# A change to a kernel

A Trainium2 kernel in raw Bass. Each change is traced through the code before it is run; then its result is given, and at the end why.

## The inputs

From the reference program:

~~~python
D_MODEL = 2048
BATCH = 1
SEQ = 256
DEPTH = 1
ATT_HEAD_DIM = 128
ATT_HEADS_PER_GROUP = 8
DILATION_GROUPS = ((128, 1), (512, 4), (2048, 16))
N_ATT_GROUPS = len(DILATION_GROUPS)
ATT_GROUP_WIDTH = ATT_HEADS_PER_GROUP * ATT_HEAD_DIM
ROPE_DIM = ATT_HEAD_DIM // 4
ROPE_THETA = 500000.0
ATT_BLOCK = 128
RET_HEADS = 8
RET_QK_DIM = D_MODEL // 16
RET_V_DIM = 2 * RET_QK_DIM
RET_CHUNK = 128
RET_ROT_BASE = 10000.0
N_EXPERT_GROUPS = 4
EXPERTS_PER_GROUP = 8
N_EXPERTS = N_EXPERT_GROUPS * EXPERTS_PER_GROUP
TOP_K = 2
EXPERT_HIDDEN = D_MODEL // 4
MOE_BLOCK = 128
ALPHA = (2.0 * DEPTH) ** 0.25
BETA = (8.0 * DEPTH) ** -0.25
LN_EPS = 1e-5
NEG_INF = -1e30
IN_SPLITS = (N_ATT_GROUPS * ATT_GROUP_WIDTH,) * 3 + (RET_HEADS * RET_QK_DIM,) * 2 + (RET_HEADS * RET_V_DIM,) * 2 + (D_MODEL,) * 2
IN_WIDTH = sum(IN_SPLITS)
kernel_name = "hybrid_dilated_attn_retention_hmoe_deepnorm"
_drawn_inputs = setup_inputs
def setup_inputs(seed: int = 0) -> dict:
    key = jax.random.key(seed)
    ks = jax.random.split(key, 17)
    f32 = jnp.float32
    L, D = DEPTH, D_MODEL
    nrm = lambda k, shape, scale: jax.random.normal(k, shape, f32) * scale
    return {
        "x": nrm(ks[0], (BATCH, SEQ, D), 1.0),
        "positions": jnp.broadcast_to(jnp.arange(SEQ, dtype=jnp.int32), (BATCH, SEQ)),
        "w_in": nrm(ks[1], (L, D, IN_WIDTH), D ** -0.5),
        "w_branch_attn": nrm(ks[2], (L, ATT_GROUP_WIDTH, D), ATT_GROUP_WIDTH ** -0.5),
        "w_branch_ret": nrm(ks[3], (L, RET_HEADS * RET_V_DIM, D), (RET_HEADS * RET_V_DIM) ** -0.5),
        "w_out": nrm(ks[4], (L, D, D), BETA * D ** -0.5),
        "ln1_scale": 1.0 + nrm(ks[5], (L, D), 0.02),
        "ln1_bias": nrm(ks[6], (L, D), 0.02),
        "w_group_router": nrm(ks[7], (L, D, N_EXPERT_GROUPS), D ** -0.5),
        "b_group_router": nrm(ks[8], (L, N_EXPERT_GROUPS), 0.01),
        "w_expert_router": nrm(ks[9], (L, N_EXPERT_GROUPS, D, EXPERTS_PER_GROUP), D ** -0.5),
        "b_expert_router": nrm(ks[10], (L, N_EXPERT_GROUPS, EXPERTS_PER_GROUP), 0.01),
        "w_expert_gate": nrm(ks[11], (L, N_EXPERTS, D, EXPERT_HIDDEN), D ** -0.5),
        "w_expert_up": nrm(ks[12], (L, N_EXPERTS, D, EXPERT_HIDDEN), D ** -0.5),
        "w_expert_down": nrm(ks[13], (L, N_EXPERTS, EXPERT_HIDDEN, D), BETA * EXPERT_HIDDEN ** -0.5),
        "ln2_scale": 1.0 + nrm(ks[14], (L, D), 0.02),
        "ln2_bias": nrm(ks[15], (L, D), 0.02),
    }
def setup_inputs(seed=0):
    import zlib
    import numpy as np
    out = dict(_drawn_inputs(seed))
    spreads = {}
    factors = {'b_group_router': 18.636, 'b_expert_router': 8.0, 'ln2_scale': 7.768, 'ln2_bias': 7.664}
    for name, (base, spread) in spreads.items():
        noise = np.random.default_rng([zlib.crc32(name.encode()), seed]).standard_normal(out[name].shape)
        drawn = base * np.exp(spread * noise) if base else spread * noise
        out[name] = __import__('jax').numpy.asarray(drawn.astype(out[name].dtype))
    for name, factor in factors.items():
        out[name] = (out[name] * factor).astype(out[name].dtype)
    return out
~~~

## The kernel

This version passes the check below. Parts that the changes do not touch are left out, as marked.

~~~python
import math
from contextlib import ExitStack
import numpy as np
import concourse.bass as bass
from concourse import mybir
F32 = mybir.dt.float32
F32R = mybir.dt.float32r
I32 = mybir.dt.int32
U32 = mybir.dt.uint32
ALU = mybir.AluOpType
ACT = mybir.ActivationFunctionType
AX_X = mybir.AxisListType.X
P = 128
SEQ = 256
TOK = SEQ // P
D = 2048
KD = D // P
CH = 512
# ... lines 19 to 21 left out
HEADS = 8
HH = HEADS // 2
# ... lines 24 to 28 left out
NE, NGRP, EPG = 32, 4, 8
HID = 512
KH = HID // P
ROWS = 32
QD = P // ROWS
QC = D // QD
ASSIGN = SEQ * 2
MORE = ASSIGN // ROWS
ALPHA = 2.0 ** 0.25
LN_EPS = 1e-5
# ... lines 39 to 46 left out
CHUNKS = (
# ... lines 48 to 94 left out
KQ = 8
UNITS = 6
GU = 4
KB2 = KH // (UNITS - GU)
QS = KD // KQ
# ... lines 100 to 102 left out
PAIRS = 4
def place(kind, e):
    return 3 * e + (-1, 0, 4)[kind]
ORDER = sorted((place(kind, e), kind, e) for e in range(2 * PAIRS) for kind in range(3))
# ... lines 107 to 116 stand in the diff
WR_LOADS = 1 + NGRP + 2 * 2 + 2
Z_TURN = {11: 0, 18: 1, 26: 2}
Z_COPY = {n + 2: j for n, j in Z_TURN.items()}
Z_LOGIT = {n + 4: j for n, j in Z_TURN.items()}
# ... lines 121 to 128 stand in the diff
NI = ROT_A + ROT_R
C_FIRST = C_INV + NI
C_TRI = C_FIRST
C_QS = C_TRI + P
C_KS = C_QS + 2 * TOK * HH
C_MASK = C_KS + 2 * TOK * HH
C_END = C_MASK + KEYS
R_IOTA = 0
R_U = R_IOTA + ASSIGN
R_ONE = R_U + P
R_E = R_ONE + P
R_P = R_E + NE
R_ROW = R_P + 1
R_ID = R_ROW + 1
R_END = R_ID + P
def constants():
    t = np.arange(P)
    first = np.zeros((P, C_END), np.float32)
    col = C_MASK
# ... lines 148 to 177 left out
def build(nc, x, positions, w_in, w_branch_attn, w_branch_ret, w_out, ln1_scale, ln1_bias,
# ... lines 179 to 182 left out
    def at(name, kb, shape, dtype=F32):
        return nc.alloc_sbuf_tensor_at(name, [P, *shape], dtype, offset=base + int(kb * KB) // 32 * 32)
# ... lines 185 to 200 left out
    OT = at("OT", 156, [HEADS, SEQ])
    RT = at("RT", 164, [2 * HEADS, SEQ])
    NAT = at("NAT", 180, [TOK, CH])
# ... lines 204 to 209 left out
    ON = at("ON", 203.2, [TOK, DH])
# ... lines 211 to 231 left out
    RH = at("RH", 0, [2 * HEADS, SEQ], F32R)
    RL = at("RL", 16, [2 * HEADS, SEQ], F32R)
    OH = at("OH", 132, [HEADS, SEQ], F32R)
    OL = at("OL", 140, [HEADS, SEQ], F32R)
# ... lines 236 to 240 left out
    W = [at(f"W{q}", kb, [2, 8 * CH]) for q, kb in enumerate((112, 48, 144, 80))]
# ... lines 242 to 244 left out
    ZACC = at("ZACC", 0, [TOK, D])
    WT0 = [at(f"WT0_{c}", kb, [8 * CH]) for c, kb in enumerate((0, 24))]
    RC = at("RC", 196, [R_END])
# ... lines 248 to 255 left out
    SEL = at("SEL", 200.5, [TOK, ROWS])
# ... lines 257 to 267 left out
    NHF = at("NHF", 202.75, [TOK])
# ... lines 269 to 291 left out
    LATER = at("LATER", 41, [2, TOK, NE])
    AC = small("AC", [TOK, NE])
    CUM = small("CUM", [TOK, NE])
# ... lines 295 to 309 left out
    TG = at("TG", 24, [HID])
    SG = at("SG", 26, [HID])
    HB = at("HB", 28, [HID])
    HT = at("HT", 30, [KH, ROWS])
    GB = at("GB", 20, [HID])
    UB = at("UB", 22, [HID])
    YH = at("YH", 32, [QC], F32R)
    YL = at("YL", 34, [QC], F32R)
# ... lines 318 to 346 stand in the diff
    PST, PNS = 0, NE
    def sem(name):
        return ctx.enter_context(nc.semaphore(name))
# ... lines 350 to 378 left out
    g_max, g_exp, v_diff, v_exp, assigned, counted, val_ready, row_done, table_ready = (
        sem("g_max"), sem("g_exp"), sem("v_diff"), sem("v_exp"), sem("assigned"), sem("counted"),
        sem("val_ready"), sem("row_done"), sem("table_ready"))
    sel_ready, gathered, xg_stored, xe_turned, xe_stored = (sem("sel_ready"), sem("gathered"), sem("xg_stored"),
                                                            sem("xe_turned"), sem("xe_stored"))
    members, ranked, xe_first = sem("members"), sem("ranked"), sem("xe_first")
    w_landed = [[sem(f"w_landed{q}_{c}") for c in range(2)] for q in range(PAIRS)]
    gu_used, d_used, w_ready = sem("gu_used"), sem("d_used"), sem("w_ready")
    odd_copied, h_summed = sem("odd_copied"), sem("h_summed")
    tanh_done, h_ready, h_turned, ht_ready = sem("tanh_done"), sem("h_ready"), sem("h_turned"), sem("ht_ready")
# ... lines 389 to 404 stand in the diff
    w_o_k = w_out.rearrange("l (k p) n -> p (l k) n", p=P)
    gate_w = w_expert_gate.rearrange("l e (j p k) h -> p (l e) j (k h)", p=P, k=KQ)
    up_w = w_expert_up.rearrange("l e (j p k) h -> p (l e) j (k h)", p=P, k=KQ)
    whole_down = w_expert_down.rearrange("l e (p k) d -> p (l e) (k d)", p=P)
    down_w = w_expert_down.rearrange("l e (p u b) d -> p (l e) u (b d)", u=UNITS - GU, b=KB2)
    def turn_index(kind, a, t=0):
# ... lines 411 to 444 left out
    GU_BANK, HT_BANK, Y_BANK, XE_BANK, SPREAD = 0, 1, 2, 3, 4
    def gu_bank(item):
        return 6 if isinstance(item, int) and item == 0 else GU_BANK
    def xe_bank(item):
        return SPREAD + 1 if isinstance(item, int) and item == 1 else XE_BANK
    def xg(item):
# ... lines 451 to 460 stand in the diff
        def load_x(q):
            if q == 0:
                for part, done in ((0, x_first), (1, x_landed[0])):
                    cols = slice(part * SEQ, (part + 1) * SEQ)
                    sp.dma_start(XN[:, :, cols], x_rows[:, :, cols]).then_inc(done, 16)
# ... lines 466 to 499 left out
        def load_down(item, k):
            q = place(2, k) % PAIRS
            sp.wait_ge(gu_used, item * GU + 2 * GU)
            sp.dma_start(W[q][:].rearrange("p u n -> p (u n)"), whole_down[:, bass.ds(item, 1), :]
                         .rearrange("p e d -> p (e d)")).then_inc(w_landed[q][0], 16)
# ... lines 505 to 573 left out
        for v, row in ((ln1_scale, 0), (ln1_bias, KD)):
            sp.dma_start(LN1R[row:row + KD], v.rearrange("l (r n) -> (l r) n", n=P)).then_inc(s1_landed, 16)
        q = place(1, 1) % PAIRS
        for part in range(4):
# ... lines 578 to 587 left out
        sp.wait_ge(gu_used, 2 * GU)
        for c in range(2):
            load_block(1, 2, 2, c)
        load_down(1, 1)
# ... lines 592 to 620 stand in the diff
                with sp.If(i < n_more):
                    sp.wait_ge(d_used, i * 2 + (NE + 1) * 2)
                    expert = sp.value_load(ITAB[0:1, bass.ds(i, 1)], min_val=0, max_val=NE - 1)
                    for kind in range(2):
                        for c in range(2):
                            sp.dma_start(W[MORE_PAIRS[kind]][:, c], (gate_w, up_w)[c][:, bass.ds(expert, 1), kind, :]
# ... lines 627 to 639 stand in the diff
        pe.sem_inc(gu_used, GU)
        pe.sem_inc(d_used, UNITS - GU)
# ... lines 642 to 795 left out
        rid = RC[:, R_ID:R_ID + P]
# ... lines 797 to 884 left out
        def turn_rows(item):
            pe.wait_ge(xg_stored, item + 1)
            for k in range(KD // QD):
# ... lines 888 to 898 stand in the diff
            for m in range(2):
                if apart:
# ... lines 901 to 906 stand in the diff
                    pe.wait_ge(w_landed[pair_q][1], item * 8 + (16 * loads_until(q, k4, (0, 1)) - 8 * k4))
            for j in range(KQ):
                k = KQ * q + j
                odd = j % 2
                if by_place and j < KQ - 1:
                    pe.wait_ge(xe_first, item * (KQ - 1) + j + 1)
                elif by_place:
                    pe.wait_ge(xe_stored, item * QS + 1)
                for m in range(2):
                    c0 = (2 * odd + m) * ROWS
                    w, at_j = WT0[m] if apart else W[pair_q][:, m], j
                    if isinstance(item, int) and item == 1 and q == 1 and m == 0:
                        w, at_j = (W11, j) if j < 2 else (w, j - 2)
                    mm = pe.matmul(PS[c0:c0 + ROWS, gu_bank(item)], rows[:, k, 0:ROWS],
                                   w[:, at_j * HID:(at_j + 1) * HID], start=k < 2, stop=k >= KD - 2)
                if gathered_between is not None and j % 2 and j < KQ - 1:
                    mm.then_inc(gu_part, 1)
                    if j == 3:
                        gather(gathered_between)
                    elif j == 5:
                        turn_rows(gathered_between)
            mm.then_inc(gu_used, 2)
# ... lines 929 to 936 left out
        def turn_hidden_more(item):
            pe.wait_ge(h_ready, item + 1)
            for b in range(KH):
                mm = pe.matmul(PS[:, HT_BANK, b * ROWS:(b + 1) * ROWS],
                               HB[0:ROWS].rearrange("p (c b) -> p b c", b=KH)[:, b],
# ... lines 942 to 948 stand in the diff
                    if not first:
                        pe.wait_ge(y_dve, item)
                if halves:
                    if b % KB2 == 0:
                        pe.wait_ge(w_landed[pair_q][b // KB2], 16 * ALL_LOADS[pair_q][b // KB2])
                elif b == 0 and more:
                    pe.wait_ge(w_landed[pair_q][0], item * 16 + 16 * (ALL_LOADS[pair_q][0] + 1 - NE))
                elif b == 0:
                    pe.wait_ge(w_landed[pair_q][0], item * 12 + (16 * loads_until(2, k4, (0, 1, 2)) - 12 * k4))
                if first and b == KB2:
# ... lines 959 to 965 stand in the diff
        def down_last():
            item = NE - 1
            pe.wait_ge(ht_ready, item + 1)
            for b in range(KH):
                u = b // KB2
                if b == 0:
                    pe.wait_ge(w_landed[LAST_PAIR][0], 16 * ALL_LOADS[LAST_PAIR][0])
# ... lines 973 to 1015 stand in the diff
            if j == 1:
                pe.wait_ge(table_ready, 1)
            if j < 2:
                pe.wait_ge(s1_landed, 32)
            else:
                pe.wait_ge(based, j - 1)
            for v in range(2):
                for r in range(QD):
                    row = v * KD + j * QD + r
                    mm = pe.matmul(PS[:, norm_bank(j) + v, r * P:(r + 1) * P],
# ... lines 1026 to 1031 stand in the diff
        count_rows()
        pe.wait_ge(sel_ready, 2 * TOK)
        gate_up(0, 0, 0, take(0), gathered_between=1)
# ... lines 1035 to 1044 left out
        down(0, 0, range(KH), first=True)
# ... lines 1046 to 1080 left out
        for i in range(NE - 7, NE - 4):
            ahead(i, i % PAIRS)
            pe.wait_ge(h_ready, i + 3)
# ... lines 1084 to 1122 stand in the diff
                    gather(i + NE)
                    turn_rows(i + NE)
                    for q in range(QS):
                        gate_up(i + NE, 0, q, take(0), more=True)
                    turn_hidden_more(i + NE)
                    down(i + NE, 0, range(KH), more=True)
# ... lines 1129 to 1158 stand in the diff
        act.sem_inc(sums_read, 1)
        act.sem_inc(turn_read, 1)
# ... lines 1161 to 1312 left out
        def rows_scaled(item, buf):
            first = isinstance(item, int) and item < 2
            act.wait_ge(xe_turned, item + 1)
            for j in range(QS):
                for k in range(KQ):
                    if first and j == 0 and k:
                        last.then_inc(xe_first, 1)
                    at_k = KQ * j + k
                    c0 = at_k % 4 * P + at_k // 4 * ROWS
# ... lines 1322 to 1338 stand in the diff
            odd_copy(item + 1)
# ... lines 1340 to 1349 left out
        with act.Fori(0, NE // 2 - 2) as i:
            ahead(2 * i + 1, 1)
# ... lines 1352 to 1385 stand in the diff
                    rows_scaled(i + NE, 0)
                    odd_copy(i + NE)
# ... lines 1388 to 1400 stand in the diff
        def angles(part):
            if part == 0:
# ... lines 1403 to 1791 left out
        def hidden(item):
            dve.wait_ge(odd_copied, item + 1)
            dve.tensor_tensor(GSUM_H[0:ROWS], PS[0:ROWS, gu_bank(item)], GB[0:ROWS], ALU.add)
            dve.tensor_tensor(USUM_H[0:ROWS], PS[ROWS:2 * ROWS, gu_bank(item)], UB[0:ROWS],
                              ALU.add).then_inc(h_summed, 1)
            dve.wait_ge(tanh_done, item + 1)
            dve.scalar_tensor_tensor(SG[0:ROWS], TG[0:ROWS], 1.0, GSUM_H[0:ROWS], ALU.add, ALU.mult)
# ... lines 1799 to 1805 stand in the diff
            dve.tensor_scalar(HIT[:].rearrange("p n t -> p (n t)"), YPR[:], PBASE[:, 0:1], None, ALU.is_equal)
            dve.drain()
# ... lines 1808 to 1842 stand in the diff
            for t in range(TOK):
                dve.scalar_tensor_tensor(ZACC[:, t, cols], ZN[:, t, cols], ALPHA, PS[:, norm_bank(j)], ALU.mult, ALU.mult)
# ... lines 1845 to 1852 left out
        for f, rows in enumerate((YPR, WTR)):
# ... lines 1854 to 1882 left out
        row_weights(NE - 3)
# ... lines 1884 to 1909 stand in the diff
                    hidden(i + NE)
# ... lines 1911 to 1913 left out
                    for t in range(TOK):
# ... lines 1915 to 1951 stand in the diff
        pool.drain()
        def rstd(var, tmp, dst, half_neg, wait, value, done):
            pool.wait_ge(wait, value)
            pool.tensor_tensor(tmp, var, EPS[:, 0:tmp.shape[1]], ALU.add)
            pool.drain()
            pool.tensor_tensor(dst, tmp, half_neg, ALU.pow).then_inc(done, 1)
# ... lines 1958 to 1960 left out
        pool.wait_ge(ln_stats, 1)
# ... lines 1962 to 1972 stand in the diff
        "w_expert_up", "w_expert_down", "ln2_scale", "ln2_bias"]
# ... lines 1974 to 1980 left out
    first, route = constants()
# ... lines 1982 to 1989 left out
~~~

## The check

Each version is built for the chip and then run in the instruction-level simulator with its race detector on. The run must end, and the outputs must be finite and agree with the reference within bounds. A version can fail by a data race, a semaphore race, a deadlock, NaN or inf, wrong values, a read of memory that it has not written, or a refusal by the build. The simulator fills memory that was never written with NaN and refuses most reads of bytes that still belong to an earlier tile.

## Change 1, to the kernel above

~~~diff
--- before.py
+++ after.py
@@ -107,10 +107,11 @@
 def loads_until(kind, k, parts):
     at = place(kind, k)
     return sum(1 for p, kd, _ in ORDER if p <= at and p % PAIRS == at % PAIRS and kd in parts)
-LAST_PAIR = place(2, NE - 3) % PAIRS
+LAST_PLACES = {(2, NE - 2): 0, (0, NE - 1): 1, (1, NE - 1): 2, (2, NE - 1): 3}
+LAST_PAIR = LAST_PLACES[2, NE - 1]
 MORE_PAIRS = (1, 2, 3)
 ALL_LOADS = [[sum(1 for e in range(NE) for kind in range(3)
-                  if (LAST_PAIR if (kind, e) == (2, NE - 1) else place(kind, e) % PAIRS) == q
+                  if LAST_PLACES.get((kind, e), place(kind, e) % PAIRS) == q
                   and (c == 0 or kind < 2 or e >= NE - 2)) for c in range(2)] for q in range(PAIRS)]
 EARLY = {14: (2, 0, 0), 30: (0, 0, 0)}
 ROUTER_AT = (3, 4, 5, 6, 7, 8, 9)
@@ -121,8 +122,6 @@
 CC_AT = 16
 FILL = 5
 LATE = {12: (0, 0, 1), 15: (2, 0, 1), 18: (0, 1, 0), 21: (0, 1, 1)}
-PIECES = [(0, 0, 2 * CH, 1, 0), (0, 2 * CH, 2 * CH, 0, 2), (1, 2 * CH, CH, 2, 0), (1, 3 * CH, CH, 3, 0),
-          (1, 0, CH, 0, 3), (1, CH, CH, 0, 4)]
 KEYS = NG * P + NG * SEQ
 C_ID = 0
 C_INV = C_ID + P
@@ -318,29 +317,33 @@
     GSUM_H = at("GSUM_H", 36, [HID])
     USUM_H = at("USUM_H", 38, [HID])
     LN1R = at("LN1R", 201.5, [P])
-    S2B = at("S2B", 112, [D])
-    B2B = at("B2B", 120, [D])
     DIAG = at("DIAG", 40, [2, 2 * TOK, P])
     HIT = at("HIT", 40, [2, SEQ])
     HITW = at("HITW", 42, [2, SEQ])
     GS = at("GS", 31, [SEQ], F32R)
     YPR = at("YPR", 176, [2 * SEQ])
     WTR = at("WTR", 178, [2 * SEQ])
-    BS2 = at("BS2", 199.75, [4, 6])
+    BS2 = at("BS2", 199.75, [TOK, 4, 6])
     MV2 = at("MV2", 200, [TOK, 2])
     VE2 = at("VE2", 200.1, [TOK])
     RSTD2 = at("RSTD2", 200.2, [TOK])
     PBASE = at("PBASE", 200.3, [1])
     WROW = at("WROW", 200.4, [1])
-    WROWL = at("WROWL", 200.44, [1])
-    GSL = at("GSL", 44, [SEQ], F32R)
-    HTL = at("HTL", 45, [KH, ROWS])
-    YHL = at("YHL", 16, [QC], F32R)
-    YLL = at("YLL", 18, [QC], F32R)
-    JUNK = at("JUNK", 128, [D])
-    ZC = [at("ZC0", 136, [D]), at("ZC1", 16, [D])]
-    RDIAG = at("RDIAG", 40, [TOK, P])
-    SUMS = at("SUMS", 201.6, [TOK, 4])
+    LN2R = at("LN2R", 201.5, [P])
+    OB = at("OB", 112, [TOK, D])
+    LNC = at("LNC", 128, [2, QC])
+    LZ = at("LZ", 132, [QC])
+    WHALF = at("WHALF", 136, [1])
+    TOKV = at("TOKV", 136.1, [TOK])
+    SLOT = at("SLOT", 136.2, [1])
+    IDX = at("IDX", 136.3, [1], I32)
+    BS3 = at("BS3", 136.4, [6])
+    MV3 = at("MV3", 136.5, [2])
+    VE3 = at("VE3", 136.6, [1])
+    RSTD3 = at("RSTD3", 136.7, [1])
+    JOIN = at("JOIN", 137, [P])
+    BSX = at("BSX", 138, [QD, 6])
+    OWN = at("OWN", 138.2, [QD, 6])
     PS = ctx.enter_context(nc.psum_tensor("PS", [P, 8, CH], F32))
     S0, S1, S2, TB = 4, 5, 6, 7
     PL = 2 * P
@@ -389,16 +392,18 @@
     y_act, y_dve, g_ready, spread, added = (sem("y_act"), sem("y_dve"), sem("g_ready"),
                                             sem("spread"), sem("added"))
     t_landed = [sem(f"t_landed{c}") for c in range(2)]
-    s1_landed, s2_landed, s1_spread, based, c_rstd, rows_done, stored = (
-        sem("s1_landed"), sem("s2_landed"), sem("s1_spread"), sem("based"), sem("c_rstd"),
-        sem("rows_done"), sem("stored"))
-    a_steps, a_mean, a_stats, d_stats, last_landed = (
-        sem("a_steps"), sem("a_mean"), sem("a_stats"), sem("d_stats"), sem("last_landed"))
-    z_saved, z_more, z_again = sem("z_saved"), sem("z_more"), sem("z_again")
-    centred, rdiag_ready, rows_summed, rows_act = (sem("centred"), sem("rdiag_ready"), sem("rows_summed"),
-                                                   sem("rows_act"))
+    s1_landed, s2_landed, s1_spread, based = (sem("s1_landed"), sem("s2_landed"), sem("s1_spread"), sem("based"))
+    last_landed, s2_spread, d_stats, c_rstd, normed, stored = (
+        sem("last_landed"), sem("s2_spread"), sem("d_stats"), sem("c_rstd"), sem("normed"), sem("stored"))
+    half_weight, slots_ready, slots_summed, idx_ready = (
+        sem("half_weight"), sem("slots_ready"), sem("slots_summed"), sem("idx_ready"))
+    lnc_ready, last_summed, part_stats, joined, last_var, last_rstd, last_done, last_stored = (
+        sem("lnc_ready"), sem("last_summed"), sem("part_stats"), sem("joined"), sem("last_var"),
+        sem("last_rstd"), sem("last_done"), sem("last_stored"))
+    again, z_more = sem("again"), sem("z_more")
     x_rows = x.rearrange("b (t p) d -> p (b t) d", p=P)
     out_rows = out.rearrange("b (t p) d -> p (b t) d", p=P)
+    out_slots = out.rearrange("b s (q c) -> (b s q) c", c=QC)
     w_in_k = w_in.rearrange("l (k p) n -> p (l k) n", p=P)
     w_a_k = w_branch_attn.rearrange("l (k p) n -> p (l k) n", p=P)
     w_r_k = w_branch_ret.rearrange("l (k p) n -> p (l k) n", p=P)
@@ -451,10 +456,6 @@
         return (XG0, XG1)[item] if isinstance(item, int) and item < 2 else XG
     def norm_bank(j):
         return SPREAD + 2 * (j % 2)
-    def y_bank(last):
-        return GU_BANK if last else Y_BANK
-    def last_bank(t, n):
-        return SPREAD + 2 * n if t == 0 else 2 - 2 * n
     block = ctx.enter_context(nc.Block())
     @block.sync
     def _(sp):
@@ -592,29 +593,42 @@
         load_first(3, 3)
         load_second(3, 3)
         load_down(2, 2)
+        sp.wait_ge(table_ready, 1)
+        sp.wait_ge(s1_spread, 4)
+        for v, row in ((ln2_scale, 0), (ln2_bias, KD)):
+            sp.dma_start(LN2R[row:row + KD], v.rearrange("l (r n) -> (l r) n", n=P)).then_inc(s2_landed, 16)
         with sp.Fori(1, NE // PAIRS - 1) as i:
             for k in range(PAIRS):
                 load_first(i * PAIRS + k, k)
                 load_second(i * PAIRS + k, k)
                 load_down(i * PAIRS + (k - 1), (k - 1) % PAIRS)
-        for e in range(NE - PAIRS, NE):
+        for e in range(NE - PAIRS, NE - 1):
             load_first(e, e % PAIRS)
             load_second(e, e % PAIRS)
-            if e < NE - 1:
-                load_down(e - 1, (e - 1) % PAIRS)
+            load_down(e - 1, (e - 1) % PAIRS)
+        def load_last(kind, e, c):
+            q = LAST_PLACES[kind, e]
+            src = down_w[:, e, c, :] if kind == 2 else (gate_w, up_w)[c][:, e, kind, :]
+            sp.dma_start(W[q][:, c], src).then_inc(w_landed[q][c], 16)
+        sp.wait_ge(d_used, (NE - 2) * 2)
+        for c in range(2):
+            load_last(2, NE - 2, c)
+        sp.wait_ge(gu_used, (NE - 1) * GU + 2)
+        for c in range(2):
+            load_last(0, NE - 1, c)
         sp.wait_ge(gu_used, NE * GU)
-        for u in range(2):
-            q = place(2, NE - 2) % PAIRS
-            sp.dma_start(W[q][:, u], down_w[:, NE - 2, u, :]).then_inc(w_landed[q][u], 16)
+        for c in range(2):
+            load_last(1, NE - 1, c)
         sp.wait_ge(d_used, (NE - 1) * 2)
-        sp.dma_start(W[LAST_PAIR][:, 0], down_w[:, NE - 1, 0, :]).then_inc(w_landed[LAST_PAIR][0], 16)
+        load_last(2, NE - 1, 0)
         for b in range(KB2):
             sp.dma_start(W[LAST_PAIR][:, 1, b * D:(b + 1) * D],
                          down_w[:, NE - 1, 1, b * D:(b + 1) * D]).then_inc((w_landed[LAST_PAIR][1], last_landed)[b], 16)
-        sp.wait_ge(gu_used, NE * GU + 2)
-        sp.dma_start(S2B[:], ln2_scale.broadcast_to((P, D))).then_inc(s2_landed, 16)
-        sp.dma_start(B2B[:], ln2_bias.broadcast_to((P, D))).then_inc(s2_landed, 16)
-        sp.wait_ge(table_ready, 1)
+        def store_rows(run):
+            sp.wait_ge(normed, 4 * run + 4)
+            for t in range(TOK):
+                sp.dma_start(out_rows[:, t], OB[:, t]).then_inc(stored, 16)
+        store_rows(0)
         n_more = sp.value_load(ITAB[0:1, MORE:MORE + 1], min_val=0, max_val=MORE)
         with sp.If(n_more > 0):
             with sp.Fori(0, MORE) as i:
@@ -627,13 +641,11 @@
                                          .rearrange("p e n -> p (e n)")).then_inc(w_landed[MORE_PAIRS[kind]][c], 16)
                     sp.dma_start(W[MORE_PAIRS[2]][:].rearrange("p u n -> p (u n)"), whole_down[:, bass.ds(expert, 1), :]
                                  .rearrange("p e d -> p (e d)")).then_inc(w_landed[MORE_PAIRS[2]][0], 16)
-        for t, c0, width, by_dve, by_act in PIECES:
-            if by_dve:
-                sp.wait_ge(rows_done, by_dve)
-            else:
-                sp.wait_ge(rows_act, by_act)
-            sp.dma_start(out_rows[:, t, c0:c0 + width], ZACC[:, t, c0:c0 + width]).then_inc(stored, 16)
-        sp.wait_ge(stored, 16 * len(PIECES))
+            sp.wait_ge(last_stored, 16)
+            store_rows(1)
+            sp.wait_ge(stored, 2 * 16 * TOK)
+        sp.wait_ge(stored, 16 * TOK)
+        sp.wait_ge(last_stored, 16)
     @block.tensor
     def _(pe):
         ident = CST[:, C_ID:C_ID + P]
@@ -888,11 +900,11 @@
                 mm = pe.transpose(PS[:, xe_bank(item), k * P:(k + 1) * P],
                                   xg(item)[:].rearrange("p (c k) -> p k c", c=P)[:, k], rid)
             mm.then_inc(xe_turned, 1)
-        def gate_up(item, k4, q, rows, more=False, gathered_between=None):
+        def gate_up(item, k4, q, rows, more=False, gathered_between=None, last=False):
             by_place = isinstance(item, int) and item < 2 and q == 0
             if not by_place:
                 pe.wait_ge(xe_stored, item * QS + (q + 1))
-            pair_q = MORE_PAIRS[q] if more else place(q, k4) % PAIRS
+            pair_q = MORE_PAIRS[q] if more else LAST_PLACES[q, item] if last else place(q, k4) % PAIRS
             apart = isinstance(item, int) and item == 0 and q == 1
             if isinstance(item, int) and item == 1 and q == 1:
                 pe.wait_ge(part_landed, 16 * 6)
@@ -901,6 +913,8 @@
                     pe.wait_ge(t_landed[m], 16 * 3)
                 elif more:
                     pe.wait_ge(w_landed[pair_q][m], item * 16 + 16 * (ALL_LOADS[pair_q][m] + 1 - NE))
+                elif last:
+                    pe.wait_ge(w_landed[pair_q][m], 16 * ALL_LOADS[pair_q][m])
                 elif m == 0:
                     pe.wait_ge(w_landed[pair_q][0], item * 12 + (16 * loads_until(q, k4, (0, 1, 2)) - 12 * k4))
                 else:
@@ -942,7 +956,7 @@
                                RC[0:ROWS, R_ID:R_ID + ROWS], start=True, stop=True)
             mm.then_inc(h_turned, 1)
         def down(item, k4, blocks, first=False, halves=False, more=False):
-            pair_q = MORE_PAIRS[2] if more else place(2, k4) % PAIRS
+            pair_q = MORE_PAIRS[2] if more else LAST_PLACES[2, item] if halves else place(2, k4) % PAIRS
             for b in blocks:
                 if b == 0:
                     pe.wait_ge(ht_ready, item + 1)
@@ -959,7 +973,7 @@
                     pe.wait_ge(w_landed[pair_q][1], 16)
                 for m in range(QD):
                     col = (b % KB2) * D + m * QC
-                    mm = pe.matmul(PS[m * ROWS:(m + 1) * ROWS, y_bank(False)], HT[:, b],
+                    mm = pe.matmul(PS[m * ROWS:(m + 1) * ROWS, Y_BANK], HT[:, b],
                                    W[pair_q][:, b // KB2, col:col + QC], start=b == 0, stop=b == KH - 1)
                 if b % KB2 == KB2 - 1:
                     mm.then_inc(d_used, 1)
@@ -973,43 +987,53 @@
                 elif b == KB2:
                     pe.wait_ge(w_landed[LAST_PAIR][1], 16 * ALL_LOADS[LAST_PAIR][1])
                 elif b == KH - 1:
-                    pe.wait_ge(y_dve, NE - 1)
-                    keep_rows(1, 0, 0)
                     pe.wait_ge(last_landed, 16)
                 for m in range(QD):
                     col = (b % KB2) * D + m * QC
-                    mm = pe.matmul(PS[m * ROWS:(m + 1) * ROWS, y_bank(True)], HTL[:, b],
-                                   W[LAST_PAIR][:, u, col:col + QC], start=b == 0, stop=b == KH - 1)
+                    mm = pe.matmul(PS[m * ROWS:(m + 1) * ROWS, XE_BANK], HT[:, b],
+                                   W[LAST_PAIR][:, u, col:col + QC], start=False, stop=b == KH - 1)
+            mm.then_inc(last_summed, 1)
+        def down_again():
+            pe.wait_ge(again, 1)
+            for b in range(KH):
+                for m in range(QD):
+                    col = (b % KB2) * D + m * QC
+                    mm = pe.matmul(PS[m * ROWS:(m + 1) * ROWS, Y_BANK], HT[:, b],
+                                   W[LAST_PAIR][:, b // KB2, col:col + QC], start=b == 0, stop=b == KH - 1)
                 if b % KB2 == KB2 - 1:
                     mm.then_inc(d_used, 1)
-        def keep_rows(t, n, m, stop=False):
-            c0 = (2 * n + m) * QC
-            return pe.matmul(PS[:, last_bank(t, n) + m], rid, ZACC[:, t, c0:c0 + QC], start=True, stop=stop)
-        def spread_rows(item, t, first=0, onto=False):
-            if t == first:
+        def gather_sums():
+            pe.wait_ge(xe_stored, NE * QS)
+            pe.wait_ge(added, (NE - 1) * 4 + 2)
+            for t in range(TOK):
+                for m in range(QD):
+                    pe.matmul(PS[m * ROWS:(m + 1) * ROWS, XE_BANK], SEL[:, t],
+                              ZACC[:, t, m * QC:(m + 1) * QC], start=t == 0, stop=False)
+        def number_slots():
+            pe.wait_ge(slots_ready, 1)
+            for m in range(QD):
+                for t in range(TOK):
+                    mm = pe.matmul(PS[m * ROWS:(m + 1) * ROWS, Y_BANK, 0:1], SEL[:, t], TOKV[:, t:t + 1],
+                                   start=t == 0, stop=t == TOK - 1)
+            mm.then_inc(slots_summed, 1)
+        def join_stats():
+            pe.wait_ge(part_stats, 1)
+            pe.matmul(PS[:, Y_BANK, 8:8 + 6 * QD], JOIN[:], BSX[:].rearrange("p j s -> p (j s)"),
+                      start=True, stop=True).then_inc(joined, 1)
+        def spread_rows(item, t):
+            if t == 0:
                 pe.wait_ge(g_ready, item + 1)
                 pe.wait_ge(y_act, item + 1)
-            if not onto:
-                pe.wait_ge(added, item * 4 + 2 * (t != first) + 2)
+            pe.wait_ge(added, item * 4 + 2 * t + 2)
             for part, y in ((0, YH), (1, YL)):
-                if t == first and part == 1:
+                if t == 0 and part == 1:
                     pe.wait_ge(y_dve, item + 1)
                 for m in range(QD):
                     rows = slice(m * ROWS, (m + 1) * ROWS)
                     mm = pe.matmul(PS[:, SPREAD + m], GS[rows, t * P:(t + 1) * P], y[rows, :],
-                                   start=part == 0 and not onto, stop=part == 1 and not onto)
+                                   start=part == 0, stop=part == 1)
                     if part == 1 and m % 2:
                         mm.then_inc(spread, 1)
-        def spread_last(item, t, n, of=(0, 1)):
-            last = item == NE - 1
-            gs, parts = (GSL, (YHL, YLL)) if last else (GS, (YH, YL))
-            for part in of:
-                for m in range(2):
-                    rows = slice((2 * n + m) * ROWS, (2 * n + m + 1) * ROWS)
-                    mm = pe.matmul(PS[:, last_bank(t, n) + m], gs[rows, t * P:(t + 1) * P],
-                                   parts[part][rows, :], start=False, stop=part == 1 and last)
-            if part == 1:
-                mm.then_inc(spread, 1)
         def take(item):
             return XE[:, item % 2]
         def spread_norm(j):
@@ -1026,6 +1050,30 @@
                                    RC[0:2 * KD, R_ID + row:R_ID + row + 1].broadcast_to((2 * KD, P)), LN1R[0:2 * KD],
                                    start=True, stop=True)
             mm.then_inc(s1_spread, 1)
+        def spread_norm2(j, run=0):
+            pe.wait_ge(s2_landed, 32)
+            if j == 0:
+                pe.wait_ge(added, ((NE - 1) * 4 + 2) if run == 0 else (NE * 4 + 2))
+            if j >= 2:
+                pe.wait_ge(normed, 4 * run + j - 1)
+            for v in range(2):
+                for r in range(QD):
+                    row = v * KD + j * QD + r
+                    mm = pe.matmul(PS[:, norm_bank(j) + v, r * P:(r + 1) * P],
+                                   RC[0:2 * KD, R_ID + row:R_ID + row + 1].broadcast_to((2 * KD, P)), LN2R[0:2 * KD],
+                                   start=True, stop=True)
+            mm.then_inc(s2_spread, 1)
+        def spread_compact():
+            pe.wait_ge(normed, 3)
+            for v in range(2):
+                for r in range(QD):
+                    row = v * KD + r
+                    for m in range(QD):
+                        col = R_ID + row + m * QD
+                        mm = pe.matmul(PS[m * ROWS:(m + 1) * ROWS, SPREAD + v, r * P:(r + 1) * P],
+                                       RC[0:2 * KD, col:col + 1].broadcast_to((2 * KD, ROWS)), LN2R[0:2 * KD],
+                                       start=True, stop=True)
+            mm.then_inc(s2_spread, 1)
         gather(0)
         place_rows()
         turn_rows(0)
@@ -1084,39 +1132,32 @@
             gate_up(i + 3, (i + 3) % PAIRS, 0, take((i + 1) % 2))
             turn_hidden(i + 2)
         ahead(NE - 4, 0)
-        pe.wait_ge(h_summed, NE - 1)
-        gate_up(NE - 1, 3, 0, take(1))
+        pe.wait_ge(h_ready, NE - 1)
         turn_hidden(NE - 2)
-        spread_rows(NE - 3, 1, first=1)
-        gate_up(NE - 1, 3, 1, take(1))
-        down(NE - 2, 2, (0, 1), halves=True)
-        pe.wait_ge(added, (NE - 3) * 4 + 4)
-        for n in range(2):
-            for m in range(2):
-                keep_rows(0, n, m)
-        spread_rows(NE - 3, 0, first=1, onto=True)
+        for t in range(TOK):
+            spread_rows(NE - 3, t)
+        down(NE - 2, 2, range(KH), halves=True)
+        for t in range(TOK):
+            spread_rows(NE - 2, t)
+        number_slots()
+        gather_sums()
+        spread_norm2(0)
+        spread_norm2(1)
+        gate_up(NE - 1, 3, 0, take(1), last=True)
+        spread_norm2(2)
+        spread_norm2(3)
+        gate_up(NE - 1, 3, 1, take(1), last=True)
+        spread_compact()
         turn_hidden(NE - 1)
-        keep_rows(1, 0, 1)
-        down(NE - 2, 2, (2, 3), halves=True)
-        pe.wait_ge(ht_ready, NE)
-        keep_rows(1, 1, 1)
         down_last()
-        pe.wait_ge(g_ready, NE - 1)
-        for t, n in ((0, 0), (0, 1), (1, 0)):
-            spread_last(NE - 2, t, n)
-        pe.wait_ge(g_ready, NE)
-        pe.wait_ge(y_act, NE)
-        for part in range(2):
-            if part == 1:
-                pe.wait_ge(y_dve, NE)
-            for t, n in ((0, 0), (0, 1), (1, 0)):
-                spread_last(NE - 1, t, n, (part,))
-        keep_rows(1, 1, 0)
-        for item in (NE - 2, NE - 1):
-            spread_last(item, 1, 1)
+        join_stats()
         n_more = pe.value_load(ITAB[0:1, MORE:MORE + 1], min_val=0, max_val=MORE)
         with pe.If(n_more > 0):
-            pe.wait_ge(z_saved, 4)
+            pe.wait_ge(joined, 1)
+            pe.wait_ge(last_done, 1)
+            down_again()
+            for t in range(TOK):
+                spread_rows(NE - 1, t)
             with pe.Fori(0, MORE) as i:
                 with pe.If(i < n_more):
                     pe.wait_ge(y_dve, i + NE)
@@ -1129,30 +1170,8 @@
                     for t in range(TOK):
                         spread_rows(i + NE, t)
             pe.wait_ge(z_more, 1)
-            for t in range(TOK):
-                for n in range(2):
-                    for m in range(2):
-                        mm = keep_rows(t, n, m, stop=True)
-            mm.then_inc(z_again, 1)
-        def put_bias(n, bank):
-            for m in range(2):
-                c0 = (2 * n + m) * CH
-                pe.matmul(PS[:, bank + m], rid, B2B[:, c0:c0 + CH], start=True, stop=False)
-        def scale_rows(t, n, bank):
-            for m in range(2):
-                c0 = (2 * n + m) * CH
-                pe.matmul(PS[:, bank + m], RDIAG[:, t], ZC[t][:, c0:c0 + CH], start=False,
-                          stop=True).then_inc(rows_summed, 1)
-        pe.wait_ge(s2_landed, 32)
-        pe.wait_ge(centred, 1)
-        put_bias(1, 4)
-        pe.wait_ge(centred, 2)
-        pe.wait_ge(rdiag_ready, 1)
-        scale_rows(0, 1, 4)
-        put_bias(0, 6)
-        pe.wait_ge(centred, 3)
-        pe.wait_ge(rdiag_ready, 2)
-        scale_rows(1, 0, 6)
+            for j in range(4):
+                spread_norm2(j, 1)
     @block.scalar
     def _(act):
         act.sem_inc(tile_used, RING)
@@ -1322,17 +1341,16 @@
                     last = act.activation(XE[:, buf, at_k], PS[:, xe_bank(item), c0:c0 + ROWS], ACT.Identity,
                                           bias=LSB[:, 1, at_k:at_k + 1], scale=LSB[:, 0, at_k:at_k + 1])
                 last.then_inc(xe_stored, 1)
-        def hidden_copy(item, ht=HT):
+        def hidden_copy(item):
             act.wait_ge(h_turned, item + 1)
-            act.activation(ht[:].rearrange("p b n -> p (b n)"), PS[:, HT_BANK, 0:KH * ROWS],
+            act.activation(HT[:].rearrange("p b n -> p (b n)"), PS[:, HT_BANK, 0:KH * ROWS],
                            ACT.Copy).then_inc(ht_ready, 1)
-        def y_high(item, last=False):
+        def y_high(item):
             act.wait_ge(d_used, (item + 2) * (UNITS - GU))
             act.wait_ge(w_ready, item + 1)
-            if not last and (not isinstance(item, int) or item):
+            if not isinstance(item, int) or item:
                 act.wait_ge(spread, item * 4)
-            act.activation((YHL if last else YH)[:], PS[:, y_bank(last)], ACT.Copy,
-                           scale=(WROWL if last else WROW)[:, 0:1]).then_inc(y_act, 1)
+            act.activation(YH[:], PS[:, Y_BANK], ACT.Copy, scale=WROW[:, 0:1]).then_inc(y_act, 1)
         def ahead(item, buf):
             hidden_copy(item)
             rows_copy(item + 2)
@@ -1352,34 +1370,15 @@
             ahead(2 * i + 2, 0)
         ahead(NE - 3, 1)
         hidden_copy(NE - 2)
+        y_high(NE - 2)
         odd_copy(NE - 1)
         hidden_tanh(NE - 1)
-        hidden_copy(NE - 1, HTL)
-        y_high(NE - 2)
-        y_high(NE - 1, last=True)
-        def row_stats(run):
-            step = run * 4
-            sums = SUMS[:, 1]
-            for n in range(2):
-                if not run:
-                    act.wait_ge(spread, NE * 4 - 2 + 2 * n)
-                at_b = last_bank(1, n)
-                act.activation(JUNK[:, 0:2 * QC], PS[:, at_b:at_b + 2], ACT.Copy,
-                               accum_out=sums[:, n:n + 1]).then_inc(a_steps, 1)
-                if n == 0:
-                    act.wait_ge(a_steps, step + 1)
-                    act.activation(sums[:, 2:3], sums[:, 0:1], ACT.Copy, scale=-1.0 / D).then_inc(a_steps, 1)
-            act.wait_ge(a_steps, step + 3)
-            act.activation(MV2[:, 1, 0:1], sums[:, 1:2], ACT.Identity, bias=sums[:, 2:3],
-                           scale=-1.0 / D).then_inc(a_mean, 1)
-            act.wait_ge(a_mean, run + 1)
-            act.activation(JUNK[:], PS[:, 0:4], ACT.Square, bias=MV2[:, 1, 0:1],
-                           accum_out=sums[:, 3:4]).then_inc(a_steps, 1)
-            act.wait_ge(a_steps, step + 4)
-            act.activation(MV2[:, 1, 1:2], sums[:, 3:4], ACT.Copy, scale=1.0 / D).then_inc(a_stats, 1)
-        row_stats(0)
+        act.wait_ge(s2_spread, 5)
+        act.activation(LNC[:], PS[:, SPREAD:SPREAD + 2], ACT.Copy).then_inc(lnc_ready, 1)
+        hidden_copy(NE - 1)
         n_more = act.value_load(ITAB[0:1, MORE:MORE + 1], min_val=0, max_val=MORE)
         with act.If(n_more > 0):
+            y_high(NE - 1)
             with act.Fori(0, MORE) as i:
                 with act.If(i < n_more):
                     rows_copy(i + NE)
@@ -1388,13 +1387,6 @@
                     hidden_tanh(i + NE)
                     hidden_copy(i + NE)
                     y_high(i + NE)
-            act.wait_ge(z_again, 1)
-            row_stats(1)
-        for i, (t, n, bank) in enumerate(((0, 1, 4), (1, 0, 6))):
-            for m in range(2):
-                c0 = (2 * n + m) * CH
-                act.wait_ge(rows_summed, 2 * i + m + 1)
-                act.activation(ZACC[:, t, c0:c0 + CH], PS[:, bank + m], ACT.Copy).then_inc(rows_act, 1)
     @block.vector
     def _(dve):
         dve.memset(SM[:, 0:P + CH], 1.0).then_inc(warm_ready, 1)
@@ -1799,7 +1791,18 @@
             dve.drain()
             dve.scalar_tensor_tensor(HB[0:ROWS], SG[0:ROWS], 0.5, USUM_H[0:ROWS], ALU.mult,
                                      ALU.mult).then_inc(h_ready, 1)
-        def row_weights(item, wrow=WROW):
+        def hidden_last():
+            item = NE - 1
+            dve.wait_ge(odd_copied, item + 1)
+            dve.tensor_tensor(GSUM_H[0:ROWS], PS[0:ROWS, gu_bank(item)], GB[0:ROWS], ALU.add)
+            dve.tensor_tensor(USUM_H[0:ROWS], PS[ROWS:2 * ROWS, gu_bank(item)], UB[0:ROWS],
+                              ALU.add).then_inc(h_summed, 1)
+            dve.wait_ge(tanh_done, item + 1)
+            dve.scalar_tensor_tensor(SG[0:ROWS], TG[0:ROWS], 1.0, GSUM_H[0:ROWS], ALU.add, ALU.mult)
+            dve.drain()
+            dve.scalar_tensor_tensor(HB[0:ROWS], SG[0:ROWS], WHALF[0:ROWS, 0:1], USUM_H[0:ROWS], ALU.mult,
+                                     ALU.mult).then_inc(h_ready, 1)
+        def row_weights(item):
             dve.drain()
             dve.tensor_scalar(PBASE[:], PBASE[:], float(ROWS), None, ALU.add)
             dve.drain()
@@ -1808,35 +1811,41 @@
             dve.tensor_tensor(HITW[:].rearrange("p n t -> p (n t)"), HIT[:].rearrange("p n t -> p (n t)"),
                               WTR[:], ALU.mult)
             dve.drain()
-            dve.tensor_reduce(wrow[:], HITW[:].rearrange("p n t -> p (n t)"), AX_X, ALU.add).then_inc(w_ready, 1)
-        def row_tokens(item, gs=GS):
-            dve.drain()
-            dve.tensor_tensor(gs[:], HIT[:, 0], HIT[:, 1], ALU.add).then_inc(g_ready, 1)
-        def y_low(item, last=False):
+            dve.tensor_reduce(WROW[:], HITW[:].rearrange("p n t -> p (n t)"), AX_X, ALU.add).then_inc(w_ready, 1)
+        def row_tokens(item):
+            dve.drain()
+            dve.tensor_tensor(GS[:], HIT[:, 0], HIT[:, 1], ALU.add).then_inc(g_ready, 1)
+        def y_low(item):
             dve.wait_ge(y_act, item + 1)
-            dve.scalar_tensor_tensor((YLL if last else YL)[:], PS[:, y_bank(last)],
-                                     (WROWL if last else WROW)[:, 0:1], (YHL if last else YH)[:].bitcast(F32),
+            dve.scalar_tensor_tensor(YL[:], PS[:, Y_BANK], WROW[:, 0:1], YH[:].bitcast(F32),
                                      ALU.mult, ALU.subtract).then_inc(y_dve, 1)
-        def add_half(item, t, n, at):
-            dve.wait_ge(spread, item * 4 + (2 * t + n + 1))
-            z = ZACC[:, t, n * 2 * QC:(n + 1) * 2 * QC].rearrange("p (m c) -> p m c", m=2)
-            dve.tensor_tensor(z, PS[:, at:at + 2], z, ALU.add).then_inc(added, 1)
         def add_rows(item, t):
             for n in range(2):
-                add_half(item, t, n, SPREAD + 2 * n)
-        def add_first(item):
-            for n in range(2):
-                dve.wait_ge(spread, item * 4 + n + 1)
-                z = ZACC[:, 1, n * 2 * QC:(n + 1) * 2 * QC].rearrange("p (m c) -> p m c", m=2)
+                dve.wait_ge(spread, item * 4 + (2 * t + n + 1))
+                z = ZACC[:, t, n * 2 * QC:(n + 1) * 2 * QC].rearrange("p (m c) -> p m c", m=2)
                 dve.tensor_tensor(z, PS[:, SPREAD + 2 * n:SPREAD + 2 * n + 2], z, ALU.add).then_inc(added, 1)
-        def first_stats(run):
-            for n in range(2):
-                if not run:
-                    dve.wait_ge(spread, NE * 4 - 4 + n)
-                for m in range(2):
-                    dve.bn_stats(BS2[:, 2 * n + m], PS[:, last_bank(0, n) + m])
-            dve.drain()
-            dve.bn_aggr(MV2[:, 0], BS2[:].rearrange("p j s -> p (j s)")).then_inc(d_stats, 1)
+        def row_stats():
+            dve.drain()
+            for t in range(TOK):
+                for j in range(4):
+                    dve.bn_stats(BS2[:, t, j], ZACC[:, t, j * CH:(j + 1) * CH])
+            dve.drain()
+            for t in range(TOK):
+                last = dve.bn_aggr(MV2[:, t], BS2[:, t].rearrange("p j s -> p (j s)"))
+            last.then_inc(d_stats, 1)
+            dve.drain()
+        def norm_rows(j, run):
+            cols = slice(j * CH, (j + 1) * CH)
+            dve.wait_ge(s2_spread, 5 * run + j + 1)
+            for t in range(TOK):
+                dve.scalar_tensor_tensor(OB[:, t, cols], ZACC[:, t, cols], MV2[:, t, 0:1], PS[:, norm_bank(j)],
+                                         ALU.subtract, ALU.mult)
+            dve.wait_ge(c_rstd, run + 1)
+            dve.drain()
+            for t in range(TOK):
+                last = dve.scalar_tensor_tensor(OB[:, t, cols], OB[:, t, cols], RSTD2[:, t:t + 1],
+                                                PS[:, norm_bank(j) + 1], ALU.mult, ALU.add)
+            last.then_inc(normed, 1)
         def norm_base(j):
             dve.wait_ge(s1_spread, j + 1)
             cols = slice(j * CH, (j + 1) * CH)
@@ -1884,26 +1893,57 @@
         add_rows(NE - 4, 1)
         row_tokens(NE - 3)
         y_low(NE - 3)
-        add_first(NE - 3)
+        add_rows(NE - 3, 0)
         row_weights(NE - 2)
-        hidden(NE - 1)
-        dve.wait_ge(spread, NE * 4 - 8)
+        add_rows(NE - 3, 1)
         row_tokens(NE - 2)
-        row_weights(NE - 1, WROWL)
-        row_tokens(NE - 1, GSL)
+        y_low(NE - 2)
+        add_rows(NE - 2, 0)
+        row_weights(NE - 1)
+        add_rows(NE - 2, 1)
+        row_tokens(NE - 1)
+        dve.tensor_scalar(WHALF[:], WROW[:], 0.5, None, ALU.mult)
+        for t in range(TOK):
+            last = dve.tensor_scalar(TOKV[:, t:t + 1], RC[:, R_P:R_P + 1], float(QD),
+                                     float(QD * (t * P - SEQ * QD)), ALU.mult, ALU.add)
+        last.then_inc(slots_ready, 1)
+        dve.tensor_tensor(SLOT[:], RC[:, R_P:R_P + 1], RC[:, R_ROW:R_ROW + 1], ALU.subtract)
+        for m in range(QD):
+            dve.tensor_scalar(JOIN[:, m * ROWS:(m + 1) * ROWS], RC[:, R_IOTA:R_IOTA + ROWS], RC[:, R_ROW:R_ROW + 1],
+                              None, ALU.is_equal)
+        dve.drain()
+        for m in range(QD):
+            dve.tensor_scalar(OWN[:, m], SLOT[:].broadcast_to((P, 6)), float(m * ROWS), None, ALU.is_equal)
+        dve.drain()
+        dve.tensor_scalar(SLOT[:], SLOT[:], 1.0 / ROWS, float(QD * SEQ * QD), ALU.mult, ALU.add)
+        row_stats()
+        for j in range(3):
+            norm_rows(j, 0)
+        hidden_last()
+        norm_rows(3, 0)
+        dve.wait_ge(slots_summed, 1)
+        dve.tensor_tensor(IDX[:], PS[:, Y_BANK, 0:1], SLOT[:], ALU.add).then_inc(idx_ready, 1)
         n_more = dve.value_load(ITAB[0:1, MORE:MORE + 1], min_val=0, max_val=MORE)
-        y_low(NE - 2)
-        y_low(NE - 1, last=True)
-        first_stats(0)
+        dve.wait_ge(last_summed, 1)
+        dve.bn_stats(BS3[:], PS[:, XE_BANK])
+        dve.drain()
+        dve.tensor_tensor(BSX[:], BS3[:, None, :].broadcast_to((P, QD, 6)), OWN[:], ALU.mult).then_inc(part_stats, 1)
+        dve.wait_ge(joined, 1)
+        dve.bn_aggr(MV3[:], PS[:, Y_BANK, 8:8 + 6 * QD])
+        dve.drain()
+        dve.tensor_scalar(VE3[:], MV3[:, 1:2], LN_EPS, None, ALU.add).then_inc(last_var, 1)
+        dve.wait_ge(lnc_ready, 1)
+        dve.scalar_tensor_tensor(LZ[:], PS[:, XE_BANK], MV3[:, 0:1], LNC[:, 0], ALU.subtract, ALU.mult)
+        dve.wait_ge(last_rstd, 1)
+        dve.drain()
+        dve.scalar_tensor_tensor(LZ[:], LZ[:], RSTD3[:, 0:1], LNC[:, 1], ALU.mult, ALU.add).then_inc(last_done, 1)
         with dve.If(n_more > 0):
-            dve.wait_ge(a_stats, 1)
-            for t in range(TOK):
-                for n in range(2):
-                    at_b = last_bank(t, n)
-                    dve.tensor_copy(ZACC[:, t, n * 2 * QC:(n + 1) * 2 * QC].rearrange("p (m c) -> p m c", m=2),
-                                    PS[:, at_b:at_b + 2]).then_inc(z_saved, 1)
-            dve.drain()
-            dve.sem_inc(added, 10)
+            dve.memset(WROW[:], 1.0)
+            dve.drain()
+            dve.sem_inc(again, 1)
+            y_low(NE - 1)
+            for t in range(TOK):
+                add_rows(NE - 1, t)
             with dve.Fori(0, MORE) as i:
                 with dve.If(i < n_more):
                     select_next(i + NE)
@@ -1915,37 +1955,10 @@
                         add_rows(i + NE, t)
             dve.drain()
             dve.sem_inc(z_more, 1)
-            dve.wait_ge(z_again, 1)
-            first_stats(1)
-            dve.wait_ge(a_stats, 2)
-        dve.drain()
-        dve.wait_ge(s2_landed, 32)
-        def centre(t, n):
-            cols = slice(n * 2 * CH, (n + 1) * 2 * CH)
-            at_b = last_bank(t, n)
-            dve.scalar_tensor_tensor(ZC[t][:, cols].rearrange("p (m c) -> p m c", m=2), PS[:, at_b:at_b + 2],
-                                     MV2[:, t, 0:1], S2B[:, cols].rearrange("p (m c) -> p m c", m=2),
-                                     ALU.add if t else ALU.subtract, ALU.mult).then_inc(centred, 1)
-        def row_diagonal(t):
-            dve.wait_ge(c_rstd, t + 1)
-            dve.tensor_scalar(RDIAG[:, t], RC[:, R_ID:R_ID + P], RSTD2[:, t:t + 1], None,
-                              ALU.mult).then_inc(rdiag_ready, 1)
-        def finish(t, c0, width):
-            cols = slice(c0, c0 + width)
-            dve.scalar_tensor_tensor(ZACC[:, t, cols], ZC[t][:, cols], RSTD2[:, t:t + 1], B2B[:, cols],
-                                     ALU.mult, ALU.add).then_inc(rows_done, 1)
-        centre(0, 0)
-        centre(0, 1)
-        row_diagonal(0)
-        dve.drain()
-        finish(0, 0, 2 * CH)
-        dve.wait_ge(a_stats, 1)
-        centre(1, 0)
-        row_diagonal(1)
-        centre(1, 1)
-        dve.drain()
-        finish(1, 2 * CH, CH)
-        finish(1, 3 * CH, CH)
+            row_stats()
+            dve.wait_ge(stored, 16 * TOK)
+            for j in range(4):
+                norm_rows(j, 1)
     @block.gpsimd
     def _(pool):
         pool.memset(EPS[:], LN_EPS)
@@ -1962,11 +1975,16 @@
         pool.tensor_tensor(RSTD1[:], VE1[:], NHF[:], ALU.pow).then_inc(ln_rstd, 1)
         pool.wait_ge(table_ready, 1)
         n_more = pool.value_load(ITAB[0:1, MORE:MORE + 1], min_val=0, max_val=MORE)
+        rstd(MV2[:, :, 1], VE2[:], RSTD2[:], NHF[:], d_stats, 1, c_rstd)
+        pool.wait_ge(last_var, 1)
+        pool.tensor_tensor(RSTD3[:], VE3[:], NHF[:, 0:1], ALU.pow).then_inc(last_rstd, 1)
+        pool.wait_ge(idx_ready, 1)
+        pool.wait_ge(stored, 16 * TOK)
+        pool.wait_ge(last_done, 1)
+        pool.indirect_dma_start(out_slots, bass.IndirectOffsetOnAxis(ap=IDX[:, 0:1], axis=0), LZ[:], None,
+                                bounds_check=QD * SEQ - 1, oob_is_err=False).then_inc(last_stored, 16)
         with pool.If(n_more > 0):
-            pool.wait_ge(d_stats, 2)
-            pool.wait_ge(a_stats, 2)
-        rstd(MV2[:, 0:1, 1], VE2[:, 0:1], RSTD2[:, 0:1], NHF[:, 0:1], d_stats, 1, c_rstd)
-        rstd(MV2[:, 1:2, 1], VE2[:, 1:2], RSTD2[:, 1:2], NHF[:, 1:2], a_stats, 1, c_rstd)
+            rstd(MV2[:, :, 1], VE2[:], RSTD2[:], NHF[:], d_stats, 2, c_rstd)
     ctx.close()
 _INS = ["x", "positions", "w_in", "w_branch_attn", "w_branch_ret", "w_out", "ln1_scale", "ln1_bias",
         "w_group_router", "b_group_router", "w_expert_router", "b_expert_router", "w_expert_gate",
~~~

### Trace

1. Hunks in order.
   - Tables: `LAST_PLACES` puts down 30 in W0, gate/up 31 in W1 and W2, and down 31 in W3. `ALL_LOADS` is recounted and `PIECES` goes.
   - Buffers: OB, LNC, LZ, WHALF to OWN at KB 112 to 139. LN2R at 201.5, and BS2 grows to 192 bytes.
   - Semaphores are replaced and `out_slots` is added. `y_bank` and `last_bank` go.
   - sync: LN2R loads, `load_last`, `store_rows`.
   - tensor: `gather_sums`, `number_slots`, `join_stats`, `down_again`, `spread_norm2`, `spread_compact`, and a new tail order.
   - scalar: an LNC copy; `y_high(NE-1)` only under the If.
   - vector: `hidden_last`, `row_stats`, `norm_rows`, compact norm of item 31.
   - gpsimd: RSTD3 and the indirect store.

2. Do the moved weights overwrite a live pair? By `place`, the last users are W0: down 28 (88), W1: gate 30 q0 (89), W2: q1 of 30 (90), W3: down 29 (91).
   - `load_last(2, 30)` waits `d_used` 60 = 2 + 29·2, after down 28.
   - `load_last(0, 31)` waits `gu_used` 126 = 4 + 30·4 + 2, after q0 of 30.
   - `load_last(1, 31)` waits 128, after q1 of 30.
   - The W3 load waits `d_used` 62, after down 29.
   All four are covered, since matmuls complete in order.

3. Do the landing counts match? W0, c=0 has places 0, 4, ..., 88 (23), plus down 30: 24. The old wait for q0 of 31 was 31·12+12 = 384 = 24·16, so the base agrees. W0, c=1: 15 gate/up places plus down 30 = 16, against the old 31·8+8 = 256. W1 and W2 exchange one load for one in both halves. W3 is unchanged. Its final half-block goes to `last_landed`, awaited at `b == KH - 1`.

4. Can SP stall at `sp.wait_ge(s1_spread, 4)` ahead of item 4's loads? `spread_rows(0)` needs `added` 2, so the base norm comes before any spread. The tail's pattern places spread i alongside gate i+2, so this precedes item 4. The exact calls are left out. The wait also orders LN2R's write after the last LN1R read; other tenants of 201.5 to 202 are not printed.

5. Tail on PE and DVE, by numbers. `turn_hidden(30)` follows `h_ready` 31. `spread_rows(29, 0)` waits `added` 118, and t=1 waits 120. ACT's `y_high(30)` needs `spread` 120, `w_ready` 31 and `d_used` 64; all come from earlier steps (down 30 gives 2+62). `y_low(30)` precedes `row_weights(31)`, so WROW is not overwritten early. GS is rewritten only after `add_rows` has waited for the spreads that read it.

6. Is there a cycle among norm and hidden? PE issues norm 0 and 1, gate q0, norm 2 (`normed` 1), norm 3 (`normed` 2), gate q1, compact (`normed` 3), then `turn_hidden(31)`. DVE runs norms 0, 1, 2, `hidden_last`, norm 3. Norm 2 needs `s2_spread` 3, before gate q1. `hidden_last` needs ACT's `odd_copy(31)`, which needs gate q1, which needs only `normed` 2. ACT's wait for `s2_spread` 5 follows its tanh; compact needs only `normed` 3. No cycle forms.

7. Banks. Norm uses 4,5 for j = 0, 2 and 6,7 for j = 1, 3. Compact rewrites 4,5 after `normed` 3, while DVE may still read 6,7. ACT then reads 4,5. Y_BANK: `number_slots` comes after `y_dve` 31; `join_stats` waits `part_stats`, issued after DVE's IDX read. GU_BANK: gate 31 comes after `h_ready` 31. None is left unordered.

8. XE_BANK holds `gather_sums` with `start=t == 0` per 32-partition quadrant, then `down_last` with `start=False`. The Trainium skill's PSUM page says the clear covers bank × written quadrants, so the four m groups do not erase each other. Nothing else writes bank 3 between them. `xe_stored` 64 proves ACT has read item 31's transposes. `added` 126 = 2 + 31·4 proves ZACC holds items 0 to 30.

9. Do new buffers hit live W0? OB, LNC, LZ and the small ones occupy 112 to 138.3, inside W0 (112 to 144). The last W0 reader is down 30. DVE writes WHALF and the rest after `add_rows(30, 1)`, whose spread follows down 30. LNC is written after `s2_spread` 5. The extra items use W1 to W3 only.

10. Weights: `WHALF` is half of WROW(31), with `row_tokens`' drain in between. HB carries the weight, so `down_last` adds weighted rows to the gathered ones. For extras `WROW` becomes 1.0, drained, before `again`; `y_high(31)` waits for `down_again` through `d_used` 66. The weight is not applied twice.

11. Index: TOKV = 4·token − 4096 and SLOT ends as m + 4096, taking R_P as partition and R_ROW as partition mod 32 (the table code is unseen). A filled slot gives 4·token + m, and an empty one gives 4096 + m, above the bound 1023 and dropped. Tokens of one expert differ, so indices do not repeat, as the DMA page requires.

12. Statistics: each partition's six values are placed in block m by OWN, and JOIN sums partitions with equal row, giving four blocks for `bn_aggr`. JOIN and OWN are drained before use. An empty slot has zero gathered rows and zero weight, so variance plus epsilon stays positive. The PSUM operands used here are one per DVE instruction.

13. Output order: Pool waits `stored` 32 before the scatter. In the extra branch SP waits `last_stored` 16 before the second store, and DVE waits `stored` 32 before rewriting OB. The later increments of `stored` therefore cannot satisfy earlier waits.

14. Extras: `d_used` reaches 66, the first load's (NE+1)·2. `y_dve` reaches 32, and `added` 130 matches both item 32 and `spread_norm2(0, 1)`. `s2_spread` waits run 6 to 9, after five in run 0. `c_rstd` 2 is produced by Pool's branch. With the old manual `added` increment removed, the natural counts fit.

15. No fault is found. The riskiest access is the scatter over rows already stored; `pool.wait_ge(stored, 16 * TOK)` closes it. Unseen tenants near 201.5 and the legality of the indirect operand leave some doubt. The forecast is a pass.

Verdict before the run: it passes the check (chance of passing: 77 in 100).

### Result

The version passed the check. It also gave the right result on a Trainium2 chip.

## Why change 1 passed

A near version was refused by the build:

~~~text
AssertionError: matmul: the stationary operand (lhsT) lowers to [[930, 32], [4, 4], [0, 32]], which must be a [K, M] pattern with exactly one free dimension (got 3 dims including the partition dim); slice or rearrange lhsT so its free dims merge (the compiler back end: "RHS AP can only have one free dimension")
  line 2001, in kernel: build(nc, *args)
  line 647, in build: @block.tensor
  line 1151, in _: spread_compact()
  line 1074, in spread_compact: mm = pe.matmul(PS[:, SPREAD + v, r * P:(r + 1) * P],
~~~

From that version to this one (the hunks that bear on the fault; 6 others are left out):

~~~diff
--- before.py
+++ after.py
@@ -342,4 +342,7 @@
     VE3 = at("VE3", 136.6, [1])
     RSTD3 = at("RSTD3", 136.7, [1])
+    JOIN = at("JOIN", 137, [P])
+    BSX = at("BSX", 138, [QD, 6])
+    OWN = at("OWN", 138.2, [QD, 6])
     PS = ctx.enter_context(nc.psum_tensor("PS", [P, 8, CH], F32))
     S0, S1, S2, TB = 4, 5, 6, 7
@@ -1018,10 +1019,6 @@
         def join_stats():
             pe.wait_ge(part_stats, 1)
-            for j in range(QD):
-                rows = slice(j * ROWS, (j + 1) * ROWS)
-                mm = pe.matmul(PS[:, Y_BANK, 8 + 6 * j:14 + 6 * j],
-                               RC[rows, R_ID + j * ROWS:R_ID + (j + 1) * ROWS][:, None, :].broadcast_to((ROWS, QD, ROWS)),
-                               BS3[rows], start=True, stop=True)
-            mm.then_inc(joined, 1)
+            pe.matmul(PS[:, Y_BANK, 8:8 + 6 * QD], JOIN[:], BSX[:].rearrange("p j s -> p (j s)"),
+                      start=True, stop=True).then_inc(joined, 1)
         def spread_rows(item, t):
             if t == 0:
@@ -1072,7 +1069,9 @@
                 for r in range(QD):
                     row = v * KD + r
-                    mm = pe.matmul(PS[:, SPREAD + v, r * P:(r + 1) * P],
-                                   RC[0:2 * KD, R_ID + row:R_ID + row + KD:QD][:, 0:QD, None]
-                                   .broadcast_to((2 * KD, QD, ROWS)), LN2R[0:2 * KD], start=True, stop=True)
+                    for m in range(QD):
+                        col = R_ID + row + m * QD
+                        mm = pe.matmul(PS[m * ROWS:(m + 1) * ROWS, SPREAD + v, r * P:(r + 1) * P],
+                                       RC[0:2 * KD, col:col + 1].broadcast_to((2 * KD, ROWS)), LN2R[0:2 * KD],
+                                       start=True, stop=True)
             mm.then_inc(s2_spread, 1)
         gather(0)
@@ -1913,4 +1909,10 @@
         last.then_inc(slots_ready, 1)
         dve.tensor_tensor(SLOT[:], RC[:, R_P:R_P + 1], RC[:, R_ROW:R_ROW + 1], ALU.subtract)
+        for m in range(QD):
+            dve.tensor_scalar(JOIN[:, m * ROWS:(m + 1) * ROWS], RC[:, R_IOTA:R_IOTA + ROWS], RC[:, R_ROW:R_ROW + 1],
+                              None, ALU.is_equal)
+        dve.drain()
+        for m in range(QD):
+            dve.tensor_scalar(OWN[:, m], SLOT[:].broadcast_to((P, 6)), float(m * ROWS), None, ALU.is_equal)
         dve.drain()
         dve.tensor_scalar(SLOT[:], SLOT[:], 1.0 / ROWS, float(QD * SEQ * QD), ALU.mult, ALU.add)
@@ -1924,5 +1926,7 @@
         n_more = dve.value_load(ITAB[0:1, MORE:MORE + 1], min_val=0, max_val=MORE)
         dve.wait_ge(last_summed, 1)
-        dve.bn_stats(BS3[:], PS[:, XE_BANK]).then_inc(part_stats, 1)
+        dve.bn_stats(BS3[:], PS[:, XE_BANK])
+        dve.drain()
+        dve.tensor_tensor(BSX[:], BS3[:, None, :].broadcast_to((P, QD, 6)), OWN[:], ALU.mult).then_inc(part_stats, 1)
         dve.wait_ge(joined, 1)
         dve.bn_aggr(MV3[:], PS[:, Y_BANK, 8:8 + 6 * QD])
~~~

The place most likely to break was the stationary operand of the new broadcast matmuls. The near version passed `RC[0:2 * KD, R_ID + row:R_ID + row + KD:QD][:, 0:QD, None]` broadcast to `(2 * KD, QD, ROWS)`. The message prints its lowering, `[[930, 32], [4, 4], [0, 32]]`: steps 4 and 0 cannot merge, so two free dims remain, and the build demands exactly one.

This version loops `for m in range(QD)` and takes one column, `RC[0:2 * KD, col:col + 1].broadcast_to((2 * KD, ROWS))`. One free dim is left, of step 0 and count 32. `col = R_ID + row + m * QD` visits the same four columns, each filling its own 32 output partitions, so the values are kept.

The near `join_stats` also broadcast its stationary operand, to `(ROWS, QD, ROWS)`; likely it would have been refused too, but the build stopped earlier (not run). Here JOIN is a materialised [P, P] tile with one free dim, and OWN puts the six statistics into BSX's blocks.

The rule comes from the message. `spread_norm` already obeyed it, broadcasting one column to `(2 * KD, P)`.

The trace in hindsight. The forecast leaned on steps 2 to 14, which close the loads, banks, counts and scatter soundly. None tested the dims of `spread_compact`'s stationary operand, the point where the near version was refused: step 7 treated that matmul for banks alone, and step 12 described JOIN's arithmetic without its shape. Recounted: 24·16 = 384, 16·16 = 256, `d_used` 64 + 2 = 66, `added` 2 + 31·4 = 126 and then 130.

Step 4 rested on left-out calls and tenants, step 11 on the unseen table code. The pass settles the doubts about the indirect operand and the unprinted tenants near 201.5 for this build and run; the chip also gave the right result.

To carry over. When a change adds a matmul whose stationary operand is a strided slice or a broadcast, write out its lowered pattern and check that exactly one free dim remains after merging.
